# One layer step: short convolution, HGRN2 recurrence and routed mixture of experts

A Trainium2 kernel in raw Bass, and a series of changes to it. Each change is traced through the code, then its result is given.

The kernel takes 256 prompt tokens and 64 sample tokens through a projection and mixing stage, then through 32 experts, four in each of eight passes. The sync queue streams weights into a `ring` of sixteen slots. An expert matrix has four quarters and fills four slots, except the matrix at `FIRST` (4 of 12 in a pass): its quarter 0 goes to `extra` and its quarters 1 to 3 to slots 8, 9 and 10. In `product`, TensorE awaits `ringIn`, `lateIn`, `startIn` or `endIn` before the quarters it reads and increments `wUsed` after each quarter, on top of a credit of `START` = 1; the load queue awaits `wUsed` before it overwrites slots. The opening pass has its own loads, later passes use `body` (the last two with `halves=True`), and the scalar and vector engines move PSUM results and, with GpSimd, prepare the selection operands.

## The inputs

The reference program's inputs, by name, type and shape:

~~~text
x_prompt: float32 [1, 256, 1024]
x_sample: float32 [8, 8, 1024]
state_conv: float32 [1, 8, 2, 512]
state_hgrn: float32 [1, 8, 4, 128, 128]
lb_logits: float32 [2, 512]
norm_mix_w: float32 [1, 1024]
w_in: float32 [1, 1024, 3584]
conv_w: float32 [1, 3, 512]
conv_b: float32 [1, 512]
gnorm_w: float32 [1, 512]
w_out: float32 [1, 1024, 1024]
norm_ffn_w: float32 [1, 1024]
router_w: float32 [1, 1024, 32]
router_b: float32 [1, 32]
w_gate: float32 [1, 32, 1024, 1024]
b_gate: float32 [1, 32, 1024]
w_up: float32 [1, 32, 1024, 1024]
b_up: float32 [1, 32, 1024]
w_down: float32 [1, 32, 1024, 1024]
b_down: float32 [1, 32, 1024]
final_norm_w: float32 [1024]
~~~

## The kernel

This version passes the check below. Parts that the changes do not touch are left out, as marked.

~~~python
import concourse.bass as bass
from concourse import mybir
from contextlib import ExitStack
def hybrid_shortconv_hgrn2_moe_step(nc, A):
    f32, bf16, u8 = mybir.dt.float32, mybir.dt.bfloat16, mybir.dt.uint8
    i32, u32 = mybir.dt.int32, mybir.dt.uint32
    ALU, ACT, AX = mybir.AluOpType, mybir.ActivationFunctionType, mybir.AxisListType
    D = 1024
    KT = D // 128
    NP, NSEQ, LS = 256, 8, 8
    NT = NP + NSEQ * LS
    TOK = [(0, 128), (128, 128), (256, 64)]
    NH = 4
    E = 32
    SLOTS = 64
    ROUNDS = NT // SLOTS
    HALF = D // 2
    WIDE = [D, D, HALF]
    TOPK = 4
    LIMIT, ALPHA, EPS = 7.0, 1.702, 1e-6
    NLEV = 7
    NR = 16
    W_CHUNK = {"f": (2, 8), "q": (4, 6), "i": (6, 10), "g": (8, 12), "cg": (10, 2), "vc": (12, 4), "bg": (14, 0)}
    L_S0, L_BIAS, L_WOUT, L_EXP = 0, 18, 20, 24
    LPE = 12
    PER_BODY = 4
    BODIES = E // PER_BODY
    MPB = 3 * PER_BODY
    FINE = 2
    FIRST = 4
    WOUT_MATRIX = 3
    def ring_value(L):
        special = (L_S0, L_S0 + 1, L_S0 + NR, L_S0 + NR + 1, L_BIAS, L_BIAS + 1)
        return 16 * sum(1 for q in range(L % NR, L + 1, NR) if q not in special)
    UNITS = ([("f", h) for h in range(NH)] + [("q", h) for h in range(NH)]
             + [("i", c, b) for c in range(2) for b in range(2)] + [("i", 0, 2)] + [("g", h) for h in range(NH)]
             + [("cg", c) for c in range(NH)] + [("vc", c) for c in range(NH)] + [("bg", c) for c in range(NH)])
    UIDX = {u: n for n, u in enumerate(UNITS)}
    UNITS_OF = [(len(UNITS) + 1) // 2, len(UNITS) // 2]
    STEPS = ([("lev", l, p) for l in range(NLEV + 1) for p in range(2)] + [("pause",), ("cross",)] + [("o", h) for h in range(NH)]
             + [("ss", h) for h in range(NH)] + [("ktok",), ("pause",), ("stp",)] + [("sts", p) for p in range(2)])
    STEPS[10:10] = [("s0q", p) for p in range(2)]
    SCHED = []
# ... lines 44 to 50 left out
    LGB = [5, 0, 1]
    LAST = [0, 6, 3]
    def load_done(L):
        for kind, (l0, _) in W_CHUNK.items():
            if l0 <= L < l0 + 2:
                return 1 + (UIDX[(kind, 0, 2)] if kind == "i" else UIDX[(kind, 2 * (L - l0) + 1)])
    ctx = ExitStack()
    with ctx:
        def sb(name, shape, dt=f32):
            return ctx.enter_context(nc.sbuf_tensor(name, shape, dt))
        def sem(name):
            return ctx.enter_context(nc.semaphore(name))
# ... lines 63 to 68 left out
        def view(region, at, pattern=None, **kw):
            n = 1
            for v in kw.pop("shape"):
                n *= v
            ap = region[:, at:at + n]
            return ap.rearrange(pattern, **kw) if pattern else ap
# ... lines 75 to 108 left out
        PT = R4[:, 1920:1920 + NT].bitcast(bf16).rearrange("p (n t) -> p n t", n=2)
# ... lines 110 to 143 left out
        P = sb("P", [128, 4, 2 * SLOTS], bf16)
        eh = sb("eh", [128, 2, SLOTS], bf16)
        ps = ctx.enter_context(nc.psum_tensor("ps", [128, 8, 512], f32))
        ringIn = [sem(f"ring_in{s}") for s in range(NR)]
        lateIn = [sem(f"late_in{g}") for g in range(4)]
        endIn = sem("end_in")
        earlyIn, woutUsed = sem("early_in"), sem("wout_used")
# ... lines 151 to 154 left out
        s0Out, stOut, tailOut, yOut = sem("s0_out"), sem("state_out"), sem("tail_out"), sem("y_out")
        parMM, histMM, xTMM, projMM, levMM, oMM = sem("par_mm"), sem("hist_mm"), sem("xT_mm"), sem("proj_mm"), sem("lev_mm"), sem("o_mm")
        s0qMM, s0qOut = sem("s0q_mm"), sem("s0q_out")
        ssMM, kTokMM, stPMM, stSMM, tailMM = sem("ss_mm"), sem("ktok_mm"), sem("stp_mm"), sem("sts_mm"), sem("tail_mm")
        woutMM, x2TMM, lgMM, posMM = sem("wout_mm"), sem("x2T_mm"), sem("lg_mm"), sem("pos_mm")
        wUsed = sem("w_used")
        xgMM, gtMM, xgTMM, hidTMM, scatMM = sem("xg_mm"), sem("gt_mm"), sem("xgT_mm"), sem("hidT_mm"), sem("scat_mm")
        unitOut = [sem(f"unit_out{n}") for n in range(2)]
# ... lines 163 to 193 left out
        s0v = s0.rearrange("p (b h) d -> p b h d", h=NH)
        biasRaw = ring[:, L_BIAS % NR:L_BIAS % NR + 2, :].rearrange("p s n -> p (s n)")
        def slot_k(L, cols):
            return ring[:, L % NR, :].rearrange("p (k n) -> p k n", n=cols)
        def later_blocks(ap, l):
            lead = " ".join("abc"[:len(ap.shape) - 1])
            v = ap.rearrange(f"{lead} (n two t) -> {lead} n two t", two=2, t=1 << (l - 1))
            return v[:, :, 1, :] if len(ap.shape) == 2 else v[:, :, :, 1, :]
        START = 1
        def bank(h):
            return 2 + 2 * (h % 2) + h // 2
        def credit(eng, *sems):
            for s in sems:
                eng.sem_inc(s, START)
        def count_of_rounds(eng):
            return eng.value_load(roundsT[0:1, :], min_val=1, max_val=ROUNDS)
# ... lines 210 to 225 left out
        def _(sp):
            def load_matrix(e, m, s):
                sp.dma_start(ring[:, s:s + 4, :].rearrange("p s n -> p (s n)"), w_exp[m][e]).then_inc(ringIn[s], 16)
            def load_half(e, m, s, half, arrived):
                at = 2 * half
                sp.dma_start(ring[:, s + at:s + at + 2, :].rearrange("p s n -> p (s n)"),
                             w_exp[m][e, :, 4 * D * half:4 * D * half + 4 * D]).then_inc(arrived, 16)
            def load_quarter(e, m, s, n, arrived, at=None):
                to = ring[:, s + (n if at is None else at), :]
                sp.dma_start(to, w_exp[m][e, :, 2 * D * n:2 * D * n + 2 * D]).then_inc(arrived, 16)
            def load_extra(e, m, arrived):
                sp.dma_start(extra, w_exp[m][e, :, 0:2 * D]).then_inc(arrived, 16)
            def load_rest(e, m, s, n0, n, arrived):
                sp.dma_start(ring[:, s + n0 - 1:s + n0 - 1 + n, :].rearrange("p s n -> p (s n)"),
                             w_exp[m][e, :, 2 * D * n0:2 * D * (n0 + n)]).then_inc(arrived, 16)
            def load_in(L, col):
                sp.dma_start(slot_k(L, 256), w_in[:, :, 256 * col:256 * col + 256]).then_inc(ringIn[L % NR], 16)
            for b, (t0, n) in enumerate(TOK[:2]):
                sp.dma_start(xb[b], A["x_prompt"][0, t0:t0 + n, :]).then_inc(xIn[b], 16)
            sp.dma_start(ident, A["consts"][:, 0:128]).then_inc(identIn, 16)
            xs_in = A["x_sample"].rearrange("s t d -> (s t) d")
            for half in range(2):
                sp.dma_start(xb[2][64 * half:64 * half + 64], xs_in[:, HALF * half:HALF * half + HALF]).then_inc(xIn[2], 16)
            sp.dma_start(consts[:, 128:], A["consts"][:, 128:]).then_inc(constIn, 16)
            sp.wait_ge(xIn[0], 16)
            for kind in ("f", "q", "i", "g"):
                for j in range(2):
                    load_in(W_CHUNK[kind][0] + j, W_CHUNK[kind][1] + j)
            sp.dma_start(s0, A["state_hgrn"][0].rearrange("b h k v -> k (b h) v")).then_inc(s0In, 16)
            for kind in ("cg", "vc", "bg"):
                for j in range(2):
                    load_in(W_CHUNK[kind][0] + j, W_CHUNK[kind][1] + j)
            sp.wait_ge(projMM, load_done(L_BIAS + 1 - NR))
            for m in range(3):
                for part in range(4):
                    sp.dma_start(biasRaw[32 * part:32 * part + 32, D * m:D * m + D], b_exp[m]).then_inc(biasIn, 16)
            for c in range(4):
                sp.wait_ge(projMM, load_done(L_WOUT + c - NR))
                sp.dma_start(slot_k(L_WOUT + c, D), w_out[:, 2 * c:2 * c + 2, :]).then_inc(ringIn[(L_WOUT + c) % NR], 16)
            for i in range(MPB):
                L = L_EXP + 4 * i
                s, e, m = L % NR, i // 3, i % 3
                if i == WOUT_MATRIX:
                    for n in range(4):
                        sp.wait_ge(*((woutUsed, n + 1) if n < 3 else (woutMM, 3)))
                        load_quarter(e, m, s, n, ringIn[s] if n == 3 else earlyIn)
                    sp.sem_inc(lateIn[s // 4], 16)
                elif i < 4:
                    for before in range(L - NR, L - NR + 4):
                        if before in (L_S0 + NR, L_S0 + NR + 1):
                            sp.wait_ge(s0Out, 16)
                        elif before in (L_BIAS, L_BIAS + 1):
                            sp.wait_ge(biasDone, 1)
                        else:
                            sp.wait_ge(projMM, load_done(before))
                    load_matrix(e, m, s)
                    sp.sem_inc(lateIn[s // 4], 16)
                elif i == FIRST:
                    sp.wait_ge(woutMM, 3)
                    load_extra(e, m, startIn[0])
                    for n, arrived in enumerate((ringIn[s], lateIn[s // 4], startIn[1])):
                        sp.wait_ge(wUsed, n + 1 + START)
                        load_quarter(e, m, s, n + 1, arrived, n)
                else:
                    sp.wait_ge(wUsed, 4 * (i - 4) + (3 if i == FIRST + 4 else 2) + START)
                    load_half(e, m, s, 0, ringIn[s])
                    sp.wait_ge(wUsed, 4 * (i - 4) + 4 + START)
                    load_half(e, m, s, 1, lateIn[s // 4])
            sp.sem_inc(endIn, 16)
            def body(first, it, halves=False, ends=False):
                for i in range(MPB):
                    s, e, m = (L_EXP + 4 * i) % NR, it * PER_BODY + i // 3, i % 3
                    used = lambda n: (first + 4 * (i - 4) + n) + it * (LPE * PER_BODY) + START
                    if i == FIRST:
                        load_extra(e, m, startIn[0])
                        if halves:
                            sp.wait_ge(wUsed, used(1))
                            load_rest(e, m, s, 1, 1, ringIn[s])
                            sp.wait_ge(wUsed, used(3))
                            load_rest(e, m, s, 2, 2, lateIn[s // 4])
                        else:
                            sp.wait_ge(wUsed, used(3))
                            load_rest(e, m, s, 1, 3, ringIn[s])
                            sp.sem_inc(lateIn[s // 4], 16)
                        sp.sem_inc(startIn[1], 16)
                    elif halves:
                        sp.wait_ge(wUsed, used(3 if i == FIRST + 4 else 2))
                        load_half(e, m, s, 0, ringIn[s])
                        if ends and i == MPB - 1:
                            sp.wait_ge(wUsed, used(3))
                            load_quarter(e, m, s, 2, lateIn[s // 4])
                            sp.wait_ge(wUsed, used(4))
                            load_quarter(e, m, s, 3, endIn)
                        else:
                            sp.wait_ge(wUsed, used(4))
                            load_half(e, m, s, 1, lateIn[s // 4])
                    else:
                        sp.wait_ge(wUsed, used(4))
                        load_matrix(e, m, s)
                        sp.sem_inc(lateIn[s // 4], 16)
                if not ends:
                    sp.sem_inc(endIn, 16)
            with sp.Fori(1, BODIES - FINE) as it:
                body(0, it)
            for n in range(BODIES - FINE, BODIES):
                body(0, n, halves=True, ends=n == BODIES - 1)
            sp.wait_ge(roundsDone, 1)
            def all_loads(r):
                with sp.Fori(0, BODIES) as it:
                    body(r * (LPE * E), it)
            further_rounds(sp, all_loads)
            yp = A["y_prompt"][0].rearrange("(b p) d -> b p d", p=128)
            ys = A["y_sample"].rearrange("s t d -> (s t) d")
            for b in range(2):
                sp.wait_ge(finDone, b + 1)
                sp.dma_start(yp[b], yout[:, b, :]).then_inc(yOut, 16)
            sp.wait_ge(finDone, 3)
            for half in range(2):
                sp.dma_start(ys[:, HALF * half:HALF * half + HALF], yout[64 * half:64 * half + 64, 2, 0:HALF]).then_inc(yOut, 16)
            sp.wait_ge(yOut, 64)
            sp.wait_ge(s0Out, 16)
            sp.wait_ge(stOut, 16)
            sp.wait_ge(tailOut, 32)
        @block.gpsimd
        def _(pool):
            credit(pool, ehDone)
            pool.wait_ge(xIn[2], 32)
            pool.dma_start(rw[:], A["router_w"][0].rearrange("(k p) e -> p k e", p=128)).then_inc(routerIn, 16)
            pool.dma_start(rb[:], A["router_b"][0].partition_broadcast(128)).then_inc(routerIn, 16)
            pool.wait_ge(s0qMM, 2)
            pool.wait_ge(f8Out, 1)
            for h in range(NH):
                pool.tensor_tensor(s0v[:, :, h, :], s0v[:, :, h, :], f8[:, h, :].unsqueeze(2).broadcast_to([128, 8, 128]),
                                   ALU.mult).then_inc(s0Scaled, 1)
            pool.wait_ge(oMM, NH)
            for p in range(2):
                pool.tensor_tensor(vSel[p], v[:, 2, 128 * p:128 * p + 128].unsqueeze(1).broadcast_to([128, 4, 128]),
                                   seqMask[:, 0:4].unsqueeze(2).broadcast_to([128, 4, 128]), ALU.mult).then_inc(vSelDone, 1)
            pool.wait_ge(stSOut, NH)
            pool.dma_start(A["new_hgrn_sample"][0].rearrange("b h k v -> k (b h) v"), s0).then_inc(s0Out, 16)
# ... lines 366 to 368 left out
            pool.tensor_copy(tail[:, :, 2:18].rearrange("p c (s w) -> p c s w", w=2),
                             u[:, :, NP + 2:].rearrange("p c (s w) -> p c s w", w=10)[:, :, :, 8:10]).then_inc(tailIn, 1)
            pool.wait_ge(woutMM, 3)
            for half in range(2):
                w = A["final_norm_w"][HALF * half:HALF * half + HALF]
                pool.dma_start(fnwRow[32 * half:32 * half + 1, :], w.unsqueeze(0)).then_inc(fnwIn, 16)
            def pick(value, par):
                pool.sem_inc(aloneP, 1)
                pool.tensor_copy(eh[:, par, :], expCol[:, value].broadcast_to([128, SLOTS])).then_inc(ehDone, 1)
            pool.wait_ge(tailIn, 1)
            def one_round(r):
                pool.wait_ge(ehDone, r * (E + 1) + START)
                pool.wait_ge(wUsed, r * (LPE * E) + START)
                pick(slice(0, 1), 0)
                with pool.Fori(0, BODIES) as it:
                    for j in range(PER_BODY):
                        pool.wait_ge(wUsed, r * (LPE * E) + (it * (LPE * PER_BODY) + LPE * j) + START)
                        pick(bass.ds(it * PER_BODY + (j + 1), 1), (j + 1) % 2)
            one_round(0)
            pool.wait_ge(roundsDone, 1)
            further_rounds(pool, one_round)
        @block.scalar
        def _(act):
# ... lines 392 to 411 left out
            for item in SCHED:
                kind = item[0]
                if kind in ("f", "q", "i", "g", "cg"):
                    n = UIDX[item]
                    src = ps[:, n % 2, 0:NT]
                    act.wait_ge(projMM, n + 1)
                    out = unitOut[n % 2]
                if kind == "f":
                    h = item[1]
                    act.activation(fdec[:, h, :], src, ACT.Sigmoid)
                    act.activation(kS[:, h, :], src, ACT.Sigmoid, scale=-1.0).then_inc(out, 1)
                elif kind == "q":
                    act.activation(q[:, item[1], :], src, ACT.Copy).then_inc(out, 1)
                elif kind == "i":
                    _, c, b = item
                    act.wait_ge(maskOut, 1)
                    if b < 2:
                        act.activation(v[:, b, 256 * c:256 * c + 256], ps[:, n % 2, 0:256], ACT.Copy).then_inc(out, 1)
                    else:
                        act.activation(v[:, 2, 0:256], ps[:, n % 2, 0:256], ACT.Copy).then_inc(out, 1)
                elif kind == "g":
                    act.activation(g[:, item[1], :], src, ACT.Sigmoid).then_inc(gSig, 1)
                elif kind == "cg":
                    act.activation(cv[:, item[1], :], src, ACT.Copy).then_inc(out, 1)
                elif kind == "cross":
                    act.wait_ge(levMM, 2 * (NLEV + 1) + 1)
                    act.activation(sc[:, :, 256:384], ps[:, 6, :].rearrange("p (h t) -> p h t", h=4), ACT.Copy)\
                       .then_inc(crossOut, 1)
                elif kind == "o":
                    h = item[1]
                    act.wait_ge(oMM, h + 1)
                    act.activation(sc[:, h, 0:NT], ps[:, bank(h), 0:NT], ACT.Square).then_inc(oSq, 1)
                elif kind == "ss":
                    h = item[1]
                    act.wait_ge(ssMM, h + 1)
                    act.activation(sc[:, h, 0:NT], ps[:, 6 + h % 2, 0:NT], ACT.Sqrt, bias=epsT[:], scale=1.0 / 128).then_inc(oRoot, 1)
                elif kind == "ktok":
                    act.wait_ge(kTokMM, 1)
                    act.wait_ge(mixDone, NH)
                    act.activation(kTok[:, 0:8, :].rearrange("p n d -> p (n d)"), ps[:, 6:8, :].rearrange("p a n -> p (a n)"),
                                   ACT.Copy)
                    act.activation(kTok[:, 8:10, :].rearrange("p n d -> p (n d)"), ps[:, 2, 0:256], ACT.Copy).then_inc(kTokOut, 1)
                elif kind == "stp":
                    act.wait_ge(stPMM, 1)
                    act.activation(stP.rearrange("p h d -> p (h d)"), ps[:, 6, :], ACT.Copy).then_inc(stPOut, 1)
# ... lines 457 to 467 left out
            def square2(b):
                act.wait_ge(x2Done, b + 1)
                if b == 2:
                    act.wait_ge(h2Parts, 1)
                act.activation(h2f[:, b % 2, 0:WIDE[b]], xb[b], ACT.Square, accum_out=st[:, 9 + b:10 + b]).then_inc(ssq2Done, 1)
            def root2(b):
                if b < 2:
                    act.wait_ge(ssq2Done, b + 1)
                    total = st[:, 9 + b:10 + b]
                else:
                    act.wait_ge(foldMM, 2)
                    total = ps[:, 4, 0:1]
                act.activation(st[:, 12 + b:13 + b], total, ACT.Sqrt, bias=epsT[:], scale=1.0 / D).then_inc(root2Done, 1)
            def part(b, p):
                act.wait_ge(resid if p else normed, b + 1)
                act.activation(h2p[:, p, b, 0:WIDE[b]], h2f[:, b % 2, 0:WIDE[b]], ACT.Copy).then_inc(partDone, 1)
            def exps(b):
                act.wait_ge(mxDone, b + 1)
                act.activation(ex[:, b, :], lg[:, b, 0:4], ACT.Exp).then_inc(exDone, 1)
            def bring_table(func, n):
                act.wait_ge(warm, n)
                act.activation(st[:, 22:23], epsT[:], func).then_inc(warm, 1)
# ... lines 490 to 507 left out
            def one_round(r):
                p0, e0 = r * (E + 1), r * E
                def keep_rows(m):
                    act.wait_ge(xgMM, m + 1 + START)
                    act.wait_ge(xgTMM, m + START)
                    act.activation(xgs, ps[:, 3, :], ACT.Copy).then_inc(xgOut, 1)
                def keep_slots(m, scattered, par):
                    act.wait_ge(gtMM, m + 1 + START)
                    act.wait_ge(scatMM, scattered + START)
                    act.activation(PT[:, par, :], ps[:, 5, 0:NT], ACT.Copy).then_inc(gtOut, 1)
# ... lines 518 to 523 left out
                with act.Fori(0, BODIES) as it:
                    for j in range(PER_BODY):
# ... lines 526 to 531 left out
                        act.wait_ge(hidTMM, e + 1 + START)
                        act.wait_ge(wUsed, e * LPE + START)
                        act.activation(hidT, ps[:, 4, :], ACT.Copy).then_inc(hidTOut, 1)
                        keep_slots(m, e * 3 + 3, (j + 1) % 2)
                        act.wait_ge(wUsed, e * LPE + LPE + START)
                        act.wait_ge(scatMM, e * 3 + 3 + START)
                        act.activation(ysb[0], ps[:, 2, :], ACT.Copy).then_inc(yHigh, 1)
# ... lines 539 to 557 left out
        def _(dve):
            count = {}
            def did(ins, s=step):
                ins.then_inc(s, 1)
                count[s.name] = count.get(s.name, 0) + 1
                return s, count[s.name]
            def need(*done):
                for s, n in done:
                    dve.wait_ge(s, n)
            credit(dve, posShift, prep, gatesDone, yRest, yLow, aDone, uDone, tDone, hidDone, xgTOut, accDone)
            TT, TS, STT = dve.tensor_tensor, dve.tensor_scalar, dve.scalar_tensor_tensor
# ... lines 569 to 576 left out
            def scale_rows(b):
                dve.wait_ge(rootDone, b + 1)
                need(did(dve.reciprocal(st[:, 6 + b:7 + b], st[:, 3 + b:4 + b])))
                TS(xs[b], xb[b], st[:, 6 + b:7 + b], None, ALU.mult).then_inc(scaleDone, 1)
            LB, CW, CB, GN, NM, NF, NG = 0, 8, 20, 24, 28, 36, 44
# ... lines 582 to 623 left out
            for item in SCHED:
# ... lines 625 to 637 left out
                elif kind == "vc":
                    c = item[1]
                    m = UIDX[("cg", c)]
                    dve.wait_ge(unitOut[m % 2], m // 2 + 1)
                    dve.wait_ge(projMM, n + 1)
                    us = u[:, c, NP + 2:].rearrange("p (s w) -> p s w", w=10)
                    did(TT(u[:, c, 2:NP + 2], src[:, 0:NP], cv[:, c, 0:NP], ALU.mult))
                    TT(us[:, :, 2:10], src[:, NP:NT].rearrange("p (s w) -> p s w", w=8),
                       cv[:, c, NP:NT].rearrange("p (s w) -> p s w", w=8), ALU.mult).then_inc(unitOut[n % 2], 1)
                elif kind == "bg":
# ... lines 648 to 655 left out
                    for j in (1, 2):
                        need(done)
                        did(STT(cp, u[:, c, j:NP + j], w(j), cp, ALU.mult, ALU.add))
                        done = did(STT(cs, us[:, :, j:8 + j], w(j), cs, ALU.mult, ALU.add))
                    dve.wait_ge(projMM, n + 1)
                    need(done)
                    TT(mixT[:, c, :], src[:, 0:NT], cv[:, c, :], ALU.mult).then_inc(unitOut[n % 2], 1)
# ... lines 663 to 732 left out
            WB = [0, 2, 4]
            def add_mixer(b):
                dve.wait_ge(woutMM, b + 1)
                mixed = ps[:, WB[b]:WB[b] + 2, :].rearrange("p a n -> p (a n)") if b < 2 else ps[:, WB[b], :]
                TT(xb[b], xb[b], mixed, ALU.add).then_inc(x2Done, 1)
            def keep_turned(b):
                dve.wait_ge(x2TMM, b + 1)
                if b:
                    dve.wait_ge(lgMM, b)
                if b < 2:
                    dve.tensor_copy(x2T, ps[:, 6:8, :].rearrange("p a (k t) -> p (a k) t", t=128)).then_inc(x2TOut, 1)
                else:
                    dve.tensor_copy(x2T[:, :, 0:64].rearrange("p (h c) t -> p h c t", h=2),
                                    ps[:, 6, :].rearrange("p (c h t) -> p h c t", c=4, h=2)).then_inc(x2TOut, 1)
            def norm_rows(b):
                dve.wait_ge(root2Done, b + 1)
                need(did(dve.reciprocal(st[:, 15 + b:16 + b], st[:, 12 + b:13 + b])))
                dve.wait_ge(x2Done, b + 1)
                TS(h2f[:, b % 2, 0:WIDE[b]], xb[b], st[:, 15 + b:16 + b], None, ALU.mult).then_inc(normed, 1)
# ... lines 752 to 769 left out
            def lower(b):
                did(TS(lg[:, b, 0:4], mx[:, b, 0:4], mx[:, b, 0:1], None, ALU.subtract), mxDone)
            def spread(b, col):
                if b < 2:
                    return TS(P[:, b, :], iota2, posm[:, b, col], None, ALU.is_equal)
                return TS(P[:, 2:4, :].rearrange("p n s -> p (n s)"), halfIota[:], posm[:, 2, col], None, ALU.is_equal)
            def place(b):
                dve.wait_ge(posMM, max(b + 1, 2))
                dve.wait_ge(selDone, b + 1)
                need(did(STT(posm[:, b, 0:E], ps[:, 5, 128 + E * b:128 + E * b + E], 1.0, sel[:, b, :], ALU.add, ALU.mult), posOut))
                return spread(b, slice(0, 1))
# ... lines 781 to 816 left out
            def count_rounds():
                need(did(dve.tensor_reduce(cmax[0:1, :], ps[0:1, 5, 256:256 + E], AX.X, ALU.max)))
                need(did(TS(st[0:1, 0:8], roundStart[0:1, :], cmax[0:1, 0:1], None, ALU.is_lt)))
                need(did(dve.tensor_reduce(cmax[0:1, :], st[0:1, 0:8], AX.X, ALU.add)))
                did(dve.tensor_copy(roundsT[0:1, :], cmax[0:1, :]), roundsDone)
            def one_round(r):
                p0, e0 = r * (E + 1), r * E
                def prepare(m, col):
                    dve.wait_ge(xgMM, m + START)
                    dve.wait_ge(gtMM, m + START)
                    for b in range(3):
                        ins = spread(b, col)
                    ins.then_inc(prep, 1)
                def keep_gates(m, col, par):
                    dve.tensor_copy(gates[:, par, :], comb[:, :, col].rearrange("p b o -> p (b o)")).then_inc(gatesDone, 1)
                def gathered(m):
                    dve.wait_ge(xgTMM, m + 1 + START)
                    TT(xgT.rearrange("p (c a s) -> p c a s", c=4, a=2),
                       ps[:, 3, :].rearrange("p (c a s) -> p c a s", c=4, a=2),
                       par[:, NG:NG + 8].rearrange("p (a c) -> p c a", a=2).unsqueeze(3).broadcast_to([128, 4, 2, SLOTS]),
                       ALU.mult).then_inc(xgTOut, 1)
                def add_rows(m0, e, par):
                    dve.wait_ge(gatesDone, m0 + START)
                    for b in range(3):
                        dve.wait_ge(scatMM, e * 3 + (b + 1) + START)
                        dve.wait_ge(accDone, e * 3 + b + START)
                        rows = ps[:, 6:8, :].rearrange("p a n -> p (a n)") if b < 2 else ps[:, 6, :]
                        STT(xb[b], rows, gates[:, par, b:b + 1], xb[b], ALU.mult, ALU.add).then_inc(accDone, 1)
                def split_rows(e):
                    dve.wait_ge(yHigh, e + 1 + START)
                    dve.wait_ge(yMid, e + START)
                    TT(yrest, ps[:, 2, :], ysb[0], ALU.subtract).then_inc(yRest, 1)
                    dve.wait_ge(yMid, e + 1 + START)
                    dve.wait_ge(yRest, e + 1 + START)
                    TT(ysb[2], yrest, ysb[1], ALU.subtract).then_inc(yLow, 1)
# ... lines 852 to 870 left out
                with dve.Fori(0, BODIES) as it:
                    for j in range(PER_BODY):
# ... lines 873 to 875 left out
                        add_rows(p0 + (it * PER_BODY + j), e, (j + 1) % 2)
                        dve.wait_ge(wUsed, e * LPE + 4 + START)
                        TS(ga, ps[:, 0, :], LIMIT, None, ALU.min).then_inc(aDone, 1)
                        dve.wait_ge(aDone, e + 1 + START)
                        dve.wait_ge(sigDone, e + 1 + START)
                        TT(gt, ga, gs, ALU.mult).then_inc(tDone, 1)
                        dve.wait_ge(wUsed, e * LPE + 8 + START)
                        TS(gu, ps[:, 1, :], LIMIT, -LIMIT, ALU.min, ALU.max).then_inc(uDone, 1)
                        dve.wait_ge(tDone, e + 1 + START)
# ... lines 885 to 900 left out
            def final_scale(b):
                dve.wait_ge(finRoot, b + 1)
                need(did(dve.reciprocal(st[:, 6 + b:7 + b], st[:, 3 + b:4 + b])))
                weight = ps[:, 4:6, :].rearrange("p a n -> p (a n)") if b < 2 else ps[:, 2, :]
                STT(yout[:, b, 0:WIDE[b]], xb[b], st[:, 6 + b:7 + b], weight, ALU.mult, ALU.mult).then_inc(finDone, 1)
# ... lines 906 to 914 left out
        def _(pe):
            MM, TR = pe.matmul, pe.transpose
            credit(pe, wUsed, xgMM, gtMM, xgTMM, hidTMM, scatMM)
            def keep_busy(n):
                for _ in range(n):
                    MM(ps[:, 1, :], busy[:, 0:128], busy[:, 128:640], start=True, stop=True)
# ... lines 921 to 926 left out
            def sum_halves(column, out):
                for half in range(2):
                    ins = MM(out[64 * half:64 * half + 64], fold[:], column, start=True, stop=True)
                return ins
# ... lines 931 to 948 left out
            for item in SCHED:
                kind = item[0]
                if item in UIDX:
# ... lines 952 to 955 left out
                    if kind == "i":
                        _, c, b = item
                        t0, nt = TOK[b]
                        L = l0 + c
                        pe.wait_ge(ringIn[L % NR], ring_value(L))
                        for k in range(KT):
                            if b < 2:
# ... lines 963 to 968 left out
                    else:
                        L, half = l0 + item[1] // 2, item[1] % 2
                        pe.wait_ge(ringIn[L % NR], ring_value(L))
                        for k in range(KT):
                            ins = MM(ps[:, n % 2, 0:NT], slot_k(L, 256)[:, k, 128 * half:128 * half + 128], hT[:, k, :],
                                     start=(k == 0), stop=(k == KT - 1))
                    ins.then_inc(projMM, 1)
                elif kind == "lev":
                    _, l, p = item
# ... lines 978 to 1043 left out
                elif kind == "ktok":
# ... lines 1045 to 1051 left out
                    for p in range(2):
                        for half, h in enumerate((p, p + 2)):
                            ins = MM(ps[64 * half:64 * half + 64, 2, 128 * p:128 * p + 128], kS[:, h, NP:NT], ident, start=True, stop=True)
                    ins.then_inc(kTokMM, 1)
                elif kind == "stp":
                    pe.wait_ge(kTokOut, 1)
                    pe.wait_ge(mixDone, NH)
# ... lines 1059 to 1062 left out
                    ins.then_inc(stPMM, 1)
                elif kind == "sts":
                    p = item[1]
                    pe.wait_ge(vSelDone, p + 1)
# ... lines 1067 to 1073 left out
            def tails():
                pe.wait_ge(tailIn, 1)
                for c in range(4):
                    ins = TR(ps[0:18, 7, 128 * c:128 * c + 128], tail[:, c, :], ident)
                ins.then_inc(tailMM, 1)
            def wout(b, k_tiles):
                t0, n = TOK[b]
                for k in k_tiles:
                    L = L_WOUT + k // 2
                    w = slot_k(L, D)[:, k % 2, :]
                    if b == 0 and k % 2 == 0:
                        pe.wait_ge(ringIn[L % NR], ring_value(L))
                    for half in range(2):
                        dst = ps[0:n, 2 * b + half, :] if b < 2 else ps[64 * half:64 * half + 64, 4, :]
                        ins = MM(dst, mixT[:, k, t0:t0 + n], w[:, 512 * half:512 * half + 512], start=(k == 0), stop=(k == KT - 1))
                    if b == 2 and k in (1, 3, 5):
                        ins.then_inc(woutUsed, 1)
                if k == KT - 1:
                    ins.then_inc(woutMM, 1)
            def turn_x2(b):
                pe.wait_ge(x2Done, b + 1)
                if b:
                    pe.wait_ge(x2TOut, b)
                for k in range(WIDE[b] // 128):
                    ins = TR(ps[:, 6 + k // 4, 128 * (k % 4):128 * (k % 4) + 128], xb[b][:, 128 * k:128 * k + 128], ident)
                ins.then_inc(x2TMM, 1)
            def logits(b):
                t0, n = TOK[b]
                pe.wait_ge(x2TOut, b + 1)
                pe.wait_ge(rwOut, 1)
                for k in range(KT):
                    for at in range(0, 128, n):
                        ins = MM(ps[at:at + n, LGB[b], E * b:E * b + E], x2T[:, k, 0:n], rw[:, k, :], start=(k == 0), stop=(k == KT - 1))
                ins.then_inc(lgMM, 1)
            def positions(b):
# ... lines 1109 to 1116 left out
                if b == 2:
                    for a, (_, na) in enumerate(TOK):
                        ins = MM(ps[:, 5, 256:256 + E], onesb[0:na, :], sel[0:na, a, :], start=(a == 0), stop=(a == 2))
                ins.then_inc(posMM, 1)
            def in_fours(ap):
                return ap.rearrange("p (q c) -> p q c", c=4)
            def half_of(ap, half):
                return ap.rearrange("p (q a c) -> p a q c", a=2, c=4)[:, half]
            def gather_block(b):
                pe.wait_ge(h2Parts, b + 1)
                for part in range(3):
                    for half in range(2):
                        to = ps[64 * half:64 * half + 64, 3, :]
                        if b < 2:
                            ins = MM(in_fours(to), P[:, b, 0:SLOTS], half_of(h2p[:, part, b, :], half), start=(b == 0 and part == 0), stop=False)
                        else:
                            for at in range(2):
                                ins = MM(in_fours(to[:, 256 * at:256 * at + 256]), P[:, 2 + at, 0:SLOTS],
                                         half_of(h2p[:, part, 2, 0:HALF], half), start=False, stop=(part == 2 and at == 1))
                return ins
            pe.wait_ge(mixDone, NH)
            pe.wait_ge(unitOut[0], UNITS_OF[0])
            pe.wait_ge(unitOut[1], UNITS_OF[1])
            def stay_busy(n):
                for _ in range(n):
                    MM(ps[:, 2, :].rearrange("p (n t) -> p n t", n=4), onesb[:], onesb[:].unsqueeze(1).broadcast_to([128, 4, 128]),
                       start=True, stop=True)
# ... lines 1144 to 1169 left out
            def one_round(r):
                p0, e0 = r * (E + 1), r * E
                def gather(m):
                    pe.wait_ge(prep, m + 1 + START)
                    pe.wait_ge(xgTOut, m + START)
                    if not isinstance(m, int):
                        gather_block(0)
                        gather_block(1)
                    gather_block(2).then_inc(xgMM, 1)
                def turn_gates(m):
                    pe.wait_ge(roundsDone, 1)
                    pe.wait_ge(prep, m + 1 + START)
                    pe.wait_ge(gtOut, m + START)
                    for b, (t0, n) in enumerate(TOK):
                        ins = MM(ps[:, 5, t0:t0 + n], P[0:n, b, :], identb[0:n, 0:n], start=True, stop=True)
                    ins.then_inc(gtMM, 1)
                def turn(m):
                    pe.wait_ge(xgOut, m + 1 + START)
                    for c in range(4):
                        ins = TR(ps[:, 3, 128 * c:128 * c + 128], fourth(xgs, c), ident)
                    ins.then_inc(xgTMM, 1)
                def scatter(b, e, par):
                    t0, n = TOK[b]
                    pe.wait_ge(accDone, e * 3 + b + START)
                    if n == 64:
                        pe.sem_inc(aloneT, 1)
                    for part in range(3):
                        for half in range(2):
                            to = ps[:, 6 + half, :] if b < 2 else ps[64 * half:64 * half + 64, 6, :]
                            ins = MM(to, PT[64 * half:64 * half + 64, par, t0:t0 + n],
                                     ysb[part][64 * half:64 * half + 64, :], start=(part == 0), stop=(part == 2))
                    ins.then_inc(scatMM, 1)
                def product(mat, bank, lhs, e, it, j, between=(), operand=None):
                    shape, cols = (in_fours, half_of) if mat < 2 else (lambda ap: ap, lambda ap, half: ap[:, 512 * half:512 * half + 512])
                    for half in range(2):
                        MM(shape(ps[64 * half:64 * half + 64, bank, :]), eh[:, j % 2, :], cols(bias3[:, mat, :], half),
                           start=True, stop=False)
                    if operand:
                        pe.wait_ge(*operand)
                    for k in range(KT):
                        n = LPE * j + 4 * mat + k // 2
                        s = (L_EXP + n) % NR
                        i = 3 * j + mat
                        if k == 0 and i == FIRST:
                            pe.wait_ge(startIn[0], (r * BODIES + it) * 16 + 16)
                        if k == 2 and i == FIRST:
                            pe.wait_ge(ringIn[s - 1], (r * BODIES + it) * (16 * PER_BODY * LPE // NR) + ring_value(L_EXP + n - 1))
                        if k == 0 and i != FIRST:
                            pe.wait_ge(ringIn[s], (r * BODIES + it) * (16 * PER_BODY * LPE // NR) + ring_value(L_EXP + n))
                        if k == 4:
                            pe.wait_ge(lateIn[s // 4], (r * BODIES + it) * (16 * MPB // 4) + 16 * (i // 4) + 16)
                        if k == 6 and i == FIRST:
                            pe.wait_ge(startIn[1], (r * BODIES + it) * 16 + 16)
                        if k == 6 and i == MPB - 1:
                            pe.wait_ge(endIn, (r * BODIES + it) * 16 + 16)
                        home = ring[:, s, :] if i != FIRST else extra if k < 2 else ring[:, (s - 1) % NR, :]
                        w = home[:, D * (k % 2):D * (k % 2) + D]
                        for half in range(2):
                            ins = MM(shape(ps[64 * half:64 * half + 64, bank, :]), lhs(k), cols(w, half),
                                     start=False, stop=(k == KT - 1))
                        if k % 2:
                            ins.then_inc(wUsed, 1)
                            if k // 2 < len(between):
                                between[k // 2]()
                def fourth(ap, c):
                    return ap.rearrange("p (q j) -> p j q", j=4)[:, c, :]
                half_c = lambda ap: (lambda k: ap[:, 128 * (k % 4) + 64 * (k // 4):128 * (k % 4) + 64 * (k // 4) + 64])
                gather(p0)
                turn_gates(p0)
                if isinstance(r, int):
                    stay_busy(1)
                turn(p0)
                if isinstance(r, int):
                    stay_busy(3)
                pe.wait_ge(zeroed, 1)
                with pe.Fori(0, BODIES) as it:
                    for j in range(PER_BODY):
                        e = e0 + (it * PER_BODY + j)
                        m0 = p0 + (it * PER_BODY + j)
                        m = p0 + (it * PER_BODY + (j + 1))
                        def scatter_before(b, e=e, m0=m0, j=j):
                            if b == 0:
                                pe.wait_ge(yLow, e + START)
                                pe.wait_ge(yMid, e + START)
                                pe.wait_ge(gtOut, m0 + START)
                            scatter(b, e, (j + 1) % 2)
                        pe.wait_ge(ehDone, m + START)
                        pe.wait_ge(xgTOut, m + START)
                        pe.wait_ge(aDone, e + START)
                        product(0, 0, half_c(xgT), e, it, j, [lambda: None] + [lambda b=b: scatter_before(b) for b in range(3)])
                        pe.wait_ge(uDone, e + START)
                        product(1, 1, half_c(xgT), e, it, j)
# ... lines 1262 to 1271 left out
            def close_round(r):
                p0, e0 = r * (E + 1), r * E
                pe.wait_ge(yMid, e0 + E + START)
                pe.wait_ge(yLow, e0 + E + START)
                pe.wait_ge(accDone, (e0 + E) * 3 + START)
                pe.wait_ge(xgTOut, p0 + (E + 1) + START)
                pe.wait_ge(gtOut, p0 + (E + 1) + START)
                pe.sem_inc(aloneT, 1)
            pe.wait_ge(earlyIn, 48)
            one_round(0)
# ... lines 1282 to 1285 left out
            pe.wait_ge(gtOut, (E + 1) + START)
            for part, ready in enumerate((yHigh, yMid, yLow)):
                pe.wait_ge(ready, E + START)
                for b, (t0, n) in enumerate(TOK):
                    for half in range(2):
                        to = ps[:, LAST[b] + half, :] if b < 2 else ps[64 * half:64 * half + 64, LAST[b], :]
# ... lines 1292 to 1306 left out
_IN = ["x_prompt", "x_sample", "state_conv", "state_hgrn", "w_in", "w_out", "router_w", "router_b", "w_gate", "b_gate",
       "w_up", "b_up", "w_down", "b_down", "final_norm_w"]
_ROWS = ["lb_logits", "conv_w", "conv_b", "gnorm_w", "norm_mix_w", "norm_ffn_w"]
_OUT = [("y_prompt", (1, 256, 1024)), ("y_sample", (8, 8, 1024)), ("new_conv_prompt", (1, 1, 2, 512)),
        ("new_hgrn_prompt", (1, 1, 4, 128, 128)), ("new_conv_sample", (1, 8, 2, 512)),
        ("new_hgrn_sample", (1, 8, 4, 128, 128))]
def _constants():
    import numpy as np
    p = np.arange(128)
    slots = np.tile(np.arange(1, 65), 2)
# ... lines 1317 to 1324 left out
def kernel(**inputs):
# ... lines 1326 to 1334 left out
    aps = {n: nc.dram_tensor("in_" + n, a.shape, mybir.dt.from_np(a.dtype), kind="ExternalInput").ap()
           for n, a in arrays.items()}
    for n, shape in _OUT:
        aps[n] = nc.dram_tensor(n, shape, mybir.dt.float32, kind="ExternalOutput").ap()
# ... lines 1339 to 1342 left out
~~~

## The check

Each version is built for the chip and then run in the instruction-level simulator with its race detector on. The run must end, and the outputs must be finite and agree with the reference within bounds. A version can fail by a data race (a PSUM bank conflict among them), a semaphore race, a deadlock, NaN or inf, wrong values, a read of memory that it has not written, or a refusal by the build. The simulator fills memory that was never written with NaN and refuses most reads of bytes that still belong to an earlier tile.

## Change 1, to the kernel above

~~~diff
--- before.py
+++ after.py
@@ -297,10 +297,10 @@
                     s, e, m = (L_EXP + 4 * i) % NR, it * PER_BODY + i // 3, i % 3
                     used = lambda n: (first + 4 * (i - 4) + n) + it * (LPE * PER_BODY) + START
                     if i == FIRST:
-                        load_extra(e, m, startIn[0])
+                        load_extra(e, m, ringIn[s])
                         if halves:
                             sp.wait_ge(wUsed, used(1))
-                            load_rest(e, m, s, 1, 1, ringIn[s])
+                            load_rest(e, m, s, 1, 1, startIn[0])
                             sp.wait_ge(wUsed, used(3))
                             load_rest(e, m, s, 2, 2, lateIn[s // 4])
                         else:
~~~

Inside `body`, `load_extra` now signals `ringIn[s]` instead of `startIn[0]`, and in the `halves` branch the following `load_rest` of one quarter signals `startIn[0]` instead of `ringIn[s]`. Two things are to be checked: whether `startIn[0]` gains 16 in every pass of `body`, with `halves` or without, and whether each `ringIn[s]` value that `product` awaits means the weights read next have landed.

With `halves` false, `load_extra(e, m, ringIn[s])` is followed by the unchanged `load_rest(e, m, s, 1, 3, ringIn[s])`. Each pass of `sp.Fori(1, BODIES - FINE)` thus adds 32 to `ringIn[8]` at `FIRST` and nothing to `startIn[0]`. That semaphore keeps the opening pass's 16, while `product` in pass 1 awaits 32 at `FIRST`: PE would stand there for good.

In pass 1 the load of matrix 0 raises `ringIn[8]` from 64 to 80, and `product` awaits 48 + 32 = 80 for it. Matrix 3's load waits for `wUsed` 49, which says only that pass 0 is multiplied. `load_extra` follows with no wait of its own and raises the same semaphore to 96. By the Trainium skill's page "DMA: Bandwidth & Descriptors", a DMA's engines add their increments independently, so two in flight can make up 80 while part of matrix 0 is missing.

PE's wait is not ordered before the second load: a semaphore race. SP reaches that load without any matmul of pass 1, so it comes before the starved `startIn[0]` can halt the run.

Verdict: it fails with a semaphore race.

Result: the version failed with a semaphore race.

~~~text
SemaphoreRace: SP (I-198) increments semaphore 108:ring_in8 from 80 to 96 and is not ordered after PE (I-3283)'s wait for it >= 80, which can be met by SP (I-175) (incremented it to 80) and also by this update: on hardware the wait may pass after either.
~~~

## Change 2, to the kernel above

This one passes the check and is taken as given; a later change starts from it.

~~~diff
--- before.py
+++ after.py
@@ -1218,8 +1218,8 @@
                             pe.wait_ge(ringIn[s], (r * BODIES + it) * (16 * PER_BODY * LPE // NR) + ring_value(L_EXP + n))
                         if k == 4:
                             pe.wait_ge(lateIn[s // 4], (r * BODIES + it) * (16 * MPB // 4) + 16 * (i // 4) + 16)
-                        if k == 6 and i == FIRST:
-                            pe.wait_ge(startIn[1], (r * BODIES + it) * 16 + 16)
+                        if k in (2, 6) and i == FIRST:
+                            pe.wait_ge(startIn[k // 4], (r * BODIES + it) * 16 + 16)
                         if k == 6 and i == MPB - 1:
                             pe.wait_ge(endIn, (r * BODIES + it) * 16 + 16)
                         home = ring[:, s, :] if i != FIRST else extra if k < 2 else ring[:, (s - 1) % NR, :]
~~~

## Change 3, on top of change 2

~~~diff
--- before.py
+++ after.py
@@ -1210,11 +1210,7 @@
                         n = LPE * j + 4 * mat + k // 2
                         s = (L_EXP + n) % NR
                         i = 3 * j + mat
-                        if k == 0 and i == FIRST:
-                            pe.wait_ge(startIn[0], (r * BODIES + it) * 16 + 16)
-                        if k == 2 and i == FIRST:
-                            pe.wait_ge(ringIn[s - 1], (r * BODIES + it) * (16 * PER_BODY * LPE // NR) + ring_value(L_EXP + n - 1))
-                        if k == 0 and i != FIRST:
+                        if k == 0:
                             pe.wait_ge(ringIn[s], (r * BODIES + it) * (16 * PER_BODY * LPE // NR) + ring_value(L_EXP + n))
                         if k == 4:
                             pe.wait_ge(lateIn[s // 4], (r * BODIES + it) * (16 * MPB // 4) + 16 * (i // 4) + 16)
~~~

In `product`, the separate `startIn[0]` and `ringIn[s - 1]` waits for `FIRST` are removed, and every matrix now waits on `ringIn[s]` at `k == 0`. Two things are to be checked: whether `ringIn[s]` at its awaited value means that `extra` has landed before the `k < 2` matmuls, and whether the waits up to `k == 2` cover the quarter read from `ring[:, (s - 1) % NR, :]`.

At `k == 0` of `FIRST`, `n` is 16 and `s` is 8, so PE awaits `ringIn[8]` at 48 in pass 0. PE passed 32 for matrix 0 before `wUsed` reached 2 and released quarter 1's load, so all 16 further counts are that load's. `load_extra` was issued earlier on the same SP queue. Both move 128 rows. By the Trainium skill's page "DMA: Bandwidth & Descriptors", each then uses all 16 engines, and an engine's increment lands only after its earlier writes. At 48, `extra` has landed. In `body`, `load_rest` stands in the same place with 128 rows.

At `k == 2`, `s` is 9 and `home` is slot 8, filled by `load_quarter(e, m, s, n + 1, arrived, n)` with `n` = 0. That is the load that made 48, so the `k == 0` wait already covers it.

The load needs only uses of matrix 0, which PE has passed by `FIRST`, so waiting earlier cannot block. The next increment, for matrix 8, waits for `wUsed` 20, after `FIRST`'s third quarter.

Verdict: it passes the check.

Result: the version passed the check.

## Change 4, on top of change 3

~~~diff
--- before.py
+++ after.py
@@ -282,12 +282,12 @@
                     sp.sem_inc(lateIn[s // 4], 16)
                 elif i == FIRST:
                     sp.wait_ge(woutMM, 3)
-                    load_extra(e, m, startIn[0])
-                    for n, arrived in enumerate((ringIn[s], lateIn[s // 4], startIn[1])):
+                    load_extra(e, m, ringIn[s])
+                    for n, arrived in enumerate((startIn[0], lateIn[s // 4], startIn[1])):
                         sp.wait_ge(wUsed, n + 1 + START)
                         load_quarter(e, m, s, n + 1, arrived, n)
                 else:
-                    sp.wait_ge(wUsed, 4 * (i - 4) + (3 if i == FIRST + 4 else 2) + START)
+                    sp.wait_ge(wUsed, 4 * (i - 4) + 2 + START)
                     load_half(e, m, s, 0, ringIn[s])
                     sp.wait_ge(wUsed, 4 * (i - 4) + 4 + START)
                     load_half(e, m, s, 1, lateIn[s // 4])
@@ -297,19 +297,19 @@
                     s, e, m = (L_EXP + 4 * i) % NR, it * PER_BODY + i // 3, i % 3
                     used = lambda n: (first + 4 * (i - 4) + n) + it * (LPE * PER_BODY) + START
                     if i == FIRST:
-                        load_extra(e, m, startIn[0])
+                        load_extra(e, m, ringIn[s])
                         if halves:
                             sp.wait_ge(wUsed, used(1))
-                            load_rest(e, m, s, 1, 1, ringIn[s])
+                            load_rest(e, m, s, 1, 1, startIn[0])
                             sp.wait_ge(wUsed, used(3))
                             load_rest(e, m, s, 2, 2, lateIn[s // 4])
                         else:
                             sp.wait_ge(wUsed, used(3))
-                            load_rest(e, m, s, 1, 3, ringIn[s])
+                            load_rest(e, m, s, 1, 3, startIn[0])
                             sp.sem_inc(lateIn[s // 4], 16)
                         sp.sem_inc(startIn[1], 16)
                     elif halves:
-                        sp.wait_ge(wUsed, used(3 if i == FIRST + 4 else 2))
+                        sp.wait_ge(wUsed, used(2))
                         load_half(e, m, s, 0, ringIn[s])
                         if ends and i == MPB - 1:
                             sp.wait_ge(wUsed, used(3))
~~~

The load queue swaps `ringIn[s]` and `startIn[0]` between `load_extra` and the load after it, and the first-half load at `FIRST + 4` waits for two uses instead of three. Two things are to be checked: whether two uses free both ring slots that `load_half` overwrites at `FIRST + 4`, and whether each `ringIn[s]` value `product` awaits counts only the loads it stands for.

At `i` = 8 the opening pass waits for 4 * 4 + 2 + 1 = 19. `wUsed` holds the credit of 1, 16 from matrices 0 to 3, and one per quarter of `FIRST`, so 19 means that `k` = 0 to 3 are done. Quarter 0 lay in `extra`, quarter 1 in slot 8, and quarter 2 in slot 9, because `home` is `ring[:, (s - 1) % NR, :]`. `load_half(e, m, s, 0, ringIn[s])` writes slots 8 and 9. PE reads slot 9 at `k` = 4 and 5, and only count 20 follows those reads. The write may land under the matmuls: a data race on `ring`.

In `body`, `load_extra` now raises `ringIn[8]` straight after matrix 3's load, which is gated by 48 * it + 1. PE's wait for matrix 0 of that pass, at 48 * it + 32, is not ordered before it, and two DMAs in flight then share the semaphore. That is a second fault, a semaphore race. SP runs the whole opening pass before it enters `body`, so the overwrite of slot 9 is met first.

Verdict: it fails with a data race.

Result: the version failed with a data race.

~~~text
RaceCondition: Single-core race (core 0)
WRITE(ring) without proper synchronization with prior op READ(ring) which is PE instruction #749, but this WRITE is only synchronized with PE instructions through #748. The current op is SDMA packets on HWDGE queue of SP (qSPDynamicHW) engines 0,1,2,3,4,5,6,7,8,9,10,11,12,13,14,15 (#54 on engine 0).
Prior Instruction I-3502 :  PE Matmult wait:S[late_in2]>=R[PE_tmp_3280] out=[dt.float32@ps_set+512:[[4096, 64], [1, 512]]] in=[dt.float32@ring_set+18432:[[32768, 128], [8, 128], [1, 4]], dt.float32@R3_set+2624:[[4608, 128], [1, 64]]] start_tensor_calc=False stop_tensor_calc=False tile_size=(128, 64) tile_position=(0, 0) 
[cut]
~~~

## Change 5, on top of change 3

~~~diff
--- before.py
+++ after.py
@@ -1214,8 +1214,8 @@
                             pe.wait_ge(ringIn[s], (r * BODIES + it) * (16 * PER_BODY * LPE // NR) + ring_value(L_EXP + n))
                         if k == 4:
                             pe.wait_ge(lateIn[s // 4], (r * BODIES + it) * (16 * MPB // 4) + 16 * (i // 4) + 16)
-                        if k in (2, 6) and i == FIRST:
-                            pe.wait_ge(startIn[k // 4], (r * BODIES + it) * 16 + 16)
+                        if k == 6 and i == FIRST:
+                            pe.wait_ge(startIn[1], (r * BODIES + it) * 16 + 16)
                         if k == 6 and i == MPB - 1:
                             pe.wait_ge(endIn, (r * BODIES + it) * 16 + 16)
                         home = ring[:, s, :] if i != FIRST else extra if k < 2 else ring[:, (s - 1) % NR, :]
~~~

In `product`, the `startIn[0]` wait at `k == 2` of `FIRST` is removed, so only `startIn[1]` at `k == 6` is still awaited there. Two things are to be checked: whether the `ringIn[s]` wait at `k == 0` ensures that `extra` has landed before it is read, and whether the increments `load_extra` makes on `startIn[0]` stay ordered with no wait on it in `product`.

At `k == 0` of `FIRST`, PE awaits `ringIn[8]` at 48 * it + 48 in round 0. The last 16 of that count come from the load that brings quarter 1: `load_quarter` in the opening pass, `load_rest` in `body`. `load_extra` precedes either on the SP queue, and all of them move 128 rows, so each runs on the same 16 engines. An engine's increment is a strongly ordered write, landing only after that engine's earlier writes. With all 16 counts in, `extra` is complete before `k` = 0 and 1 read it, and slot 8 before `k` = 2.

`load_extra` still adds 16 to `startIn[0]`. Those increments are themselves earlier writes of the same engines, so they too have landed when the `ringIn[8]` wait passes. The next `load_extra` stands behind matrix 3's load, which awaits `wUsed` 48 * (it + 1) + 1, a count PE makes only after the whole pass, `FIRST` included. Two passes' increments are never in flight together, and the same count frees `extra` for its next contents. The `k == 6` wait uses `startIn[1]`, which `load_extra` does not raise.

Verdict: it passes the check.

Result: the version passed the check.
